# A change to a kernel

A Trainium2 kernel in raw Bass. Each change is traced through the code before it is run; then its result is given, and at the end why.

## The inputs

From the reference program:

~~~python
D_MODEL = 1024
BATCH = 1
SEQ = 512
DEPTH = 2
N_MIXERS = 2
DILATED_GROUPS = ((128, 1), (512, 4), (2048, 16))
N_DIL_GROUPS = len(DILATED_GROUPS)
A_HEADS = 16
A_HEAD_DIM = D_MODEL // A_HEADS
ATTN_BLOCK = 128
ROPE_THETA = 10000.0
GDN_HEADS = 8
GDN_HEAD_DIM = D_MODEL // GDN_HEADS
GDN_WIDTH = GDN_HEADS * GDN_HEAD_DIM
CONV_WIDTH = 4
GDN_CHUNK = 64
N_EXPERTS = 64
TOP_K = 8
N_EXPERT_GROUPS = 8
TOPK_GROUPS = 4
EXPERT_DIM = 256
SHARED_DIM = 256
ROUTED_SCALE = 2.5
MOE_BLOCK = 128
ALPHA = (2 * DEPTH) ** 0.25
BETA = (8 * DEPTH) ** -0.25
LN_EPS = 1e-5
RMS_EPS = 1e-6
kernel_name = "hybrid_dilated_attn_gdn_moe_deepnorm"
~~~

The reference program's inputs, by name, type and shape:

~~~text
x: float32 [1, 512, 1024]
c: float32 [1, 1024]
positions: int32 [1, 512]
ada_w: float32 [2, 2, 1024, 3072]
ada_b: float32 [2, 2, 3072]
ln_g: float32 [2, 2, 1024]
ln_b: float32 [2, 2, 1024]
attn_w_in: float32 [1, 1024, 9216]
attn_w_out: float32 [1, 1024, 1024]
gdn_w_in: float32 [1, 1024, 4112]
gdn_conv_w: float32 [1, 4, 3072]
gdn_a_log: float32 [1, 8]
gdn_dt_bias: float32 [1, 8]
gdn_norm_w: float32 [1, 128]
gdn_w_out: float32 [1, 1024, 1024]
router_w: float32 [2, 1024, 64]
router_bias: float32 [2, 64]
expert_w1: float32 [2, 64, 1024, 256]
expert_w3: float32 [2, 64, 1024, 256]
expert_w2: float32 [2, 64, 256, 1024]
shared_w1: float32 [2, 1024, 256]
shared_w3: float32 [2, 1024, 256]
shared_w2: float32 [2, 256, 1024]
~~~

## The kernel

This version passes the check below. Parts that the changes do not touch are left out, as marked.

~~~python
from contextlib import ExitStack
import numpy as np
import concourse.bass as bass
from concourse import mybir
F32 = mybir.dt.float32
BF16 = mybir.dt.bfloat16
I32 = mybir.dt.int32
U32 = mybir.dt.uint32
ALU = mybir.AluOpType
ACT = mybir.ActivationFunctionType
AX = mybir.AxisListType
P = 128
SEQ, D = 512, 1024
TT = SEQ // P
KT = D // P
# ... lines 16 to 26 left out
GH, GD = 8, 128
CONV = 4
# ... lines 29 to 36 left out
    def sb(self, name, shape, dt=F32):
        return self.ctx.enter_context(self.nc.sbuf_tensor(f"{self.tag}_{name}", shape, dt))
    def ps(self, name, shape, dt=F32):
        return self.ctx.enter_context(self.nc.psum_tensor(f"{self.tag}_{name}", shape, dt))
    def sem(self, name):
        s = self.ctx.enter_context(self.nc.semaphore(f"{self.tag}_{name}"))
        self.sems.append(s)
        return s
# ... lines 45 to 52 left out
    def __init__(self, eng, sem, base=0):
        self.eng, self.sem, self.base, self.n = eng, sem, base, 0
    def do(self, ins):
        ins.then_inc(self.sem, 1)
        self.n += 1
        return ins
# ... lines 59 to 62 left out
def alloc_core(nc, ctx):
    c = Core()
    def sb(name, shape, dt=F32):
        return ctx.enter_context(nc.sbuf_tensor(f"core_{name}", shape, dt))
    c.x = sb("x", [P, TT, D])
    c.hT = sb("hT", [P, KT, SEQ])
    c.ada = sb("ada", [P, 3, D])
    c.c = sb("c", [P, KT])
    c.ident = sb("ident", [P, P])
    c.ones = sb("ones", [P, P])
    c.upper = sb("upper", [P, P])
    return c
def setup_stage(nc, c, A):
    st = Stage(nc, "setup")
    loaded, filled, selected = st.sem("loaded"), st.sem("filled"), st.sem("selected")
    with nc.Block() as block:
# ... lines 79 to 83 left out
        def _(dve):
            nc.vector.memset(c.ident[:], 0.0).then_inc(filled, 1)
            nc.vector.memset(c.upper[:], 1.0).then_inc(filled, 1)
            nc.vector.memset(c.ones[:], 1.0).then_inc(filled, 1)
            dve.wait_ge(loaded, 32)
        @block.gpsimd
        def _(pool):
            pool.wait_ge(filled, 3)
            pool.affine_select(out=c.ident[:], in_=c.ident[:], compare_op=ALU.not_equal, fill=1.0, base=0,
                               pattern=[[-1, P]], channel_multiplier=1).then_inc(selected, 1)
            pool.affine_select(out=c.upper[:], in_=c.upper[:], compare_op=ALU.is_ge, fill=0.0, base=0,
# ... lines 95 to 97 left out
class AdaRows:
    TURNS = 4
    QA = 3 * D // TURNS
# ... lines 101 to 131 left out
    def total(self, pe, i, m, outs):
        half = self.QA // 2
        pe.wait_ge(self.used, self.steps * i + KT * (m + 1) + self.slots)
        for n, out in enumerate(outs):
            last = self.nc.tensor.matmul(out, self.c.ones[:], self.acc[:, m, n * half:(n + 1) * half], start=True, stop=True)
# ... lines 137 to 139 left out
        dve.wait_ge(self.bias_in, 16 * i + 16)
        dve.wait_ge(self.summed, self.n * i + m + 1 + self.n)
        for n, out in enumerate(outs):
            r = self.row[:, m, n * half:(n + 1) * half]
            self.nc.vector.tensor_tensor(r, out[0:1], r, ALU.add).then_inc(self.ready, 1)
    def cols(self, t, i):
        return t[self.first:self.first + self.n, bass.ds(i * self.QA, self.QA)].rearrange("(a m) n -> a m n", a=1)
    def load_bias(self, sp, i):
        sp.wait_ge(self.stored, 16 * i + 16)
        sp.sem_inc(self.asked, 1)
        sp.dma_start(self.row[:], self.cols(self.bias, i)).then_inc(self.bias_in, 16)
    def store(self, sp, i):
        sp.wait_ge(self.ready, 2 * self.n * i + 2 * self.n)
        sp.sem_inc(self.asked, 1)
        sp.dma_start(self.cols(self.rows, i), self.row[:]).then_inc(self.stored, 16)
def norm_stage(nc, c, A, norm, mod, ada_rows=None, h_rows=None, out=None, weights=None):
    direct = mod is not None and ada_rows is None
# ... lines 157 to 163 stand in the diff
    w_used, ada_sum, ada_ready = sem("w_used"), sem("ada_sum"), sem("ada_ready")
    dve_step, var_ready, std_ready = sem("dve_step"), sem("var_ready"), sem("std_ready")
    h_ready, turned, laid = sem("h_ready"), sem("turned"), sem("laid")
    less_ready, xn_ready, pool_step = sem("less_ready"), sem("xn_ready"), sem("pool_step")
    x_ready = [sem(f"x_ready{t}") for t in range(TT)]
    if norm is not None:
        g = st.sb("g", [P, D])
        b = st.sb("b", [P, D])
        gh = st.sb("gh", [P, D])
        bh = st.sb("bh", [P, D])
        stats = st.sb("stats", [P, TT, 2, 6])
        mv = st.sb("mv", [P, TT, 2])
        std = st.sb("std", [P, TT])
# ... lines 177 to 183 stand in the diff
        cb = st.sb("cb", [P, KT, P])
        ada_ps = [st.ps(f"ada{n}", [P, 512]) for n in range(6)]
    if mod is not None:
        h = st.sb("h", [P, TT, D])
        tp = [st.ps(f"tp{n}", [P, 4, P]) for n in range(2)]
        aw = A["ada_w"][mod // 2, mod % 2].rearrange("(p k) n -> p k n", k=KT)
    def row(t, i):
        return t[i // 2, i % 2].rearrange("(a n) -> a n", a=1).partition_broadcast(P)
    with nc.Block() as block:
        @block.sync
        def _(sp):
            if weights is not None:
                if norm is not None:
                    sp.wait_ge(rows_in, 32)
                sp.wait_ge(bias_in, 16)
                weights.load_early(sp)
            if direct:
                for k in range(KT):
                    if k >= SLOTS:
                        sp.wait_ge(w_used, k - SLOTS + 1)
                    sp.dma_start(w[:, k % SLOTS], aw[:, k]).then_inc(w_in[k % SLOTS], 16)
# ... lines 205 to 216 stand in the diff
        def _(act):
            if norm is not None:
                act.dma_start(g[:], row(A["ln_g"], norm)).then_inc(rows_in, 16)
                act.dma_start(b[:], row(A["ln_b"], norm)).then_inc(rows_in, 16)
            if direct:
                act.dma_start(bias[:], row(A["ada_b"], mod)).then_inc(bias_in, 16)
            elif mod is not None:
                act.dma_start(c.ada[:].rearrange("p a n -> p (a n)"),
                              ada_rows[mod].rearrange("(a n) -> a n", a=1).partition_broadcast(P)).then_inc(bias_in, 16)
            if norm is not None:
                act.wait_ge(var_ready, TT)
                nc.scalar.activation(std[:], mv[:, :, 1], ACT.Sqrt, bias=eps[:]).then_inc(std_ready, 1)
                act.wait_ge(less_ready, 1)
                for t in range(TT):
                    nc.scalar.activation(xn[:, t], c.x[:, t], ACT.Identity, scale=std[:, t:t + 1], bias=less[:, t:t + 1])\
                        .then_inc(xn_ready, 1)
            if mod is not None:
                for t in range(TT):
                    for q in range(2):
                        act.wait_ge(turned, 2 * t + q + 1)
                        nc.scalar.copy(c.hT[:, 4 * q:4 * q + 4, t * P:(t + 1) * P], tp[q][:]).then_inc(laid, 1)
                act.wait_ge(laid, 2 * TT)
        @block.vector
        def _(dve):
# ... lines 241 to 243 left out
            if norm is not None:
# ... lines 245 to 256 left out
                dve.wait_ge(rows_in, 32)
            if mod is not None:
                dve.wait_ge(bias_in, 16)
            if norm is not None and mod is not None:
# ... lines 261 to 270 left out
            elif mod is not None:
# ... lines 272 to 281 left out
            if norm is not None:
                for t in range(TT):
                    if t not in on_pool:
# ... lines 285 to 289 left out
            if mod is not None:
                dve.wait_ge(h_ready, TT)
        if norm is not None:
            @block.gpsimd
            def _(pool):
                pool.wait_ge(rows_in, 32)
                for n, t in enumerate(on_pool):
                    pool.wait_ge(xn_ready, t + 1)
                    if mod is not None:
# ... lines 299 to 302 left out
                for t in on_pool:
                    pool.wait_ge(x_ready[t], 1)
        @block.tensor
        def _(pe):
# ... lines 307 to 314 left out
            if mod is not None:
                for t in range(TT):
                    pe.wait_ge(h_ready, t + 1)
                    for q in range(2):
                        if t:
                            pe.wait_ge(laid, 2 * t - 1 + q)
                        for k in range(4):
                            last = nc.tensor.transpose(tp[q][:, k], h[:, t, 4 * q + k::KT], c.ident[:])
                        last.then_inc(turned, 1)
    st.close()
def attention_stage(nc, c, A, ada_rows):
    st = Stage(nc, "attn")
# ... lines 327 to 366 left out
    sem = st.sem
    w_in = [sem(f"w_in{n}") for n in range(SLOTS)]
    proj_done, proj_free = sem("proj_done"), sem("proj_free")
# ... lines 370 to 372 left out
    tp_done, pT_ready, pv_done, o_ready = sem("tp_done"), sem("pT_ready"), sem("pv_done"), sem("o_ready")
# ... lines 374 to 388 left out
    with nc.Block() as block:
        @block.sync
        def _(sp):
            sp.sem_inc(ada.stored, 16)
            with sp.Fori(0, QUADS) as i:
                ada.load_bias(sp, i)
                for n, (g, s) in enumerate(chunks):
                    sp.wait_ge(proj_done, NPROJ * i + 2 * n + 2)
                    sp.sem_inc(turn_seen, 1)
                    sp.dma_start(w[:, n % SLOTS], w_dram[:, :, g, s, bass.ds(i * QF, QF)]).then_inc(w_in[n % SLOTS], 16)
                ada.store(sp, i)
            for n in range(4):
                if n < SLOTS:
                    sp.wait_ge(proj_done, NPROJ * QUADS + 2 * n + 2)
                else:
                    sp.wait_ge(y_done, TT * (n - SLOTS + 1))
                sp.dma_start(w[:, n % SLOTS], wo_dram[:, :, n * QF:(n + 1) * QF]).then_inc(w_in[n % SLOTS], 16)
# ... lines 406 to 418 stand in the diff
                    for half_ in range(2):
                        act.wait_ge(proj_done, NPROJ * i + n + 1 + PC)
                        if s == 2:
                            nc.scalar.copy(v[:, g, 2 * half_:2 * half_ + 2, :],
                                           proj[n % 2][:].rearrange("p (t f) -> p t f", f=QF)).then_inc(proj_free, 1)
                        else:
                            act.wait_ge(rot_done, NROT * i + m + 1)
                            nc.scalar.copy(raw[:, m % 2], proj[n % 2][:]).then_inc(proj_free, 1)
                            act.wait_ge(proj_free, NPROJ * i + n + 3)
                            for d in range(4):
                                e = d ^ 1
                                act.dma_start(swp[32 * d:32 * d + 32, m % 2], raw[32 * e:32 * e + 32, m % 2])\
                                   .then_inc(swp_in[m % 2], 16)
                            m += 1
                        n += 1
                for step in range(UNITS + 1):
                    u = step - 1
                    if u >= 0:
                        act.wait_ge(tp_done, UNITS * i + u + 3)
                        act.wait_ge(pv_done, UNITS * i + u + 1)
                        nc.scalar.copy(probT[:, u % 2], tp[:, 0:6].rearrange("p b q -> p (b q)")).then_inc(pT_ready, 1)
# ... lines 440 to 472 left out
        def _(dve):
# ... lines 474 to 504 left out
            with dve.Fori(0, QUADS) as i:
                ch = Chain(dve, dve_step, DVE_T * i + first)
                m = 0
                for g in range(GROUPS):
                    for s in range(2):
                        for pair in range(2):
                            dve.wait_ge(proj_free, NPROJ * i + 2 * 3 * g + 2 * (s + 1) + pair + 3)
# ... lines 512 to 582 left out
        def _(pe):
# ... lines 584 to 587 left out
            with pe.Fori(0, QUADS) as i:
                n = 0
                for j, (g, s) in enumerate(chunks):
                    pe.wait_ge(w_in[j % SLOTS], 16 * (CH // SLOTS) * i + 16 * (j // SLOTS + 1))
                    for half_ in range(2):
                        pe.wait_ge(proj_free, NPROJ * i + n + 1)
                        if s == 2:
                            for t in range(2 * half_, 2 * half_ + 2):
                                toks = slice(t * P, (t + 1) * P) if g == 0 else slice(t, SEQ, RES)
                                for kk in range(KT):
                                    last = nc.tensor.matmul(proj[n % 2][:, t % 2 * QF:(t % 2 + 1) * QF],
                                                            c.hT[:, kk, toks], w[:, j % SLOTS, kk], start=kk == 0, stop=kk == KT - 1)
                        else:
                            for kk in range(KT):
                                last = nc.tensor.matmul(proj[n % 2][:], w[:, j % SLOTS, kk, half_ * P:(half_ + 1) * P],
                                                        c.hT[:, kk, :], start=kk == 0, stop=kk == KT - 1)
# ... lines 604 to 609 left out
                for step in range(UNITS + 4):
# ... lines 611 to 623 left out
                    if 0 <= u < UNITS:
                        pe.wait_ge(p_ready, UNITS * i + u + 3)
                        pe.wait_ge(pT_ready, UNITS * i + u + 1)
                        for b in range(6):
                            last = nc.tensor.transpose(tp[:, b], prob[:, u % 2, b * P:(b + 1) * P], c.ident[:])
                        last.then_inc(tp_done, 1)
                    u = step - 2
                    if 0 <= u < UNITS:
                        pair, r = u // 8, u // 2 % RES
                        pe.wait_ge(pT_ready, UNITS * i + u + 2)
# ... lines 634 to 642 left out
                    if u >= 0 and u % 2:
# ... lines 644 to 646 left out
                        nc.tensor.transpose(po[:, 0:P], o[:, u // 2 % 2], c.ident[:]).then_inc(oT_done, 1)
# ... lines 648 to 651 left out
                    j = n * TT + t
                    if j >= 2:
                        pe.wait_ge(y_used, j - 1)
                    for kk in range(KT):
                        last = nc.tensor.matmul(proj[j % 2][:, 0:QF], oT[:, kk, t * P:(t + 1) * P], w[:, n % SLOTS, kk],
                                                start=kk == 0, stop=kk == KT - 1)
                    last.then_inc(y_done, 1)
    st.close(gathers=True)
class ExpertWeights:
    EARLY = 3
    def __init__(self, nc, A, l):
        self.nc, self.A, self.l = nc, A, l
        self.st = st = Stage(nc, f"weights{l}")
        self.w13 = st.sb("w13", [P, 4, 2, KT, ED])
        self.w2 = st.sb("w2", [P, 2, 2, D])
        self.rw = st.sb("rw", [P, KT, NE])
        self.rb = st.sb("rb", [P, NE])
# ... lines 669 to 674 stand in the diff
        return self.w13[:, slot, a].rearrange("p k n -> p (k n)")
    def down_slot(self, slot):
        return self.w2[:, slot].rearrange("p k n -> p (k n)")
    def load_up(self, sp, e, slot, done):
        for a, src in enumerate(self.up_dram):
            sp.dma_start(self.up_slot(slot, a), src[:, bass.ds(e, 1)].rearrange("p a n -> p (a n)")).then_inc(done, 16)
    def load_down(self, sp, e, slot, done):
        sp.dma_start(self.down_slot(slot), self.down_dram[:, bass.ds(e, 1)].rearrange("p a n -> p (a n)")).then_inc(done, 16)
    def load_early(self, sp):
        sp.dma_start(self.rw[:], self.A["router_w"][self.l].rearrange("(p k) n -> p k n", k=KT)).then_inc(self.router_in, 16)
        sp.dma_start(self.rb[:], self.A["router_bias"][self.l].rearrange("(a n) -> a n", a=1).partition_broadcast(P))\
            .then_inc(self.router_in, 16)
        for e in range(self.EARLY):
            self.load_up(sp, e, e, self.w13_in[e])
            if e < 2:
                self.load_down(sp, e, e, self.w2_in[e])
def moe_stage(nc, c, A, l, h_rows, y_rows, ew):
    st = Stage(nc, f"moe{l}")
# ... lines 693 to 695 left out
    w13, w2, rw, rb, w13_in, w2_in, router_in = ew.w13, ew.w2, ew.rw, ew.rb, ew.w13_in, ew.w2_in, ew.router_in
    xg = st.sb("xg", [P, 2, D])
# ... lines 698 to 701 left out
    ysb = st.sb("ysb", [P, 2, D])
    acc = st.sb("acc", [P, 2, D])
# ... lines 704 to 732 left out
    before = st.sb("before", [P, P], BF16)
# ... lines 734 to 739 left out
    py = [st.ps(f"py{n}", [P, 512]) for n in range(2)]
# ... lines 741 to 743 left out
    sem = st.sem
    turns_over = sem("turns_over")
    consts = sem("consts")
    sh_in, sh_h, sh_silu, sh_hh, sh_th, sh_hT, sh_y, sh_acc = [sem("sh_" + x) for x in "in h silu hh th hT y acc".split()]
# ... lines 748 to 757 left out
    ov = {x: sem("ov_" + x) for x in
          "w pcol hot idxp idx tx xTa xTd h silu hh th hT y ysb out turn".split()}
# ... lines 760 to 763 left out
    yg = w13[:, 0:2].rearrange("p s a k e -> p (s a k e)").rearrange("p (n k d) -> p n k d", k=YG, d=D)
# ... lines 765 to 768 left out
        for u in range(4):
            step(0, u, FIRST)
        with eng.Fori(1, NE // 4 - 1) as i:
            for u in range(4):
                step(i, u, None)
        for u in range(4):
            step(NE // 4 - 1, u, LAST)
    def further(eng, block):
        total = eng.value_load(ovi[0:1, OVB:OVB + 1], min_val=0, max_val=OVB)
        for lo, hi in ((0, 2), (2, OVB)):
            with eng.If(lo < total):
                with eng.Fori(lo, hi) as j:
                    with eng.If(j < total):
                        block(j)
                eng.sem_inc(turns_over, 1)
    def column(t, e, where):
        return t[:, :, bass.ds(e, 1)] if where is None else t[:, :, e:e + 1]
    with nc.Block() as block:
        @block.sync
        def _(sp):
            for e in range(ew.EARLY, 4):
                ew.load_up(sp, e, e, w13_in[e])
            with sp.Fori(0, NE // 4 - 1) as i:
                for u in range(4):
                    e = 4 * i + u
                    sp.wait_ge(h_done, e + 3)
                    sp.sem_inc(gathering, 1)
                    ew.load_up(sp, e + 4, u, w13_in[u])
                    sp.wait_ge(y_done, e + 3)
                    sp.sem_inc(gathering, 1)
                    ew.load_down(sp, e + 2, u % 2, w2_in[u % 2])
            for e in range(NE - 4, NE - 2):
                sp.wait_ge(y_done, e + 3)
                ew.load_down(sp, e + 2, e % 2, w2_in[e % 2])
            sp.wait_ge(h_done, NE + 1)
            for a, name in enumerate(("shared_w1", "shared_w3")):
                sp.dma_start(ew.up_slot(2, a), A[name][l].rearrange("(p k) n -> p (k n)", k=KT)).then_inc(sh_in, 16)
            sp.wait_ge(y_done, NE + 1)
            sp.dma_start(ew.down_slot(0), A["shared_w2"][l].rearrange("(p k) n -> p (k n)", k=2)).then_inc(sh_in, 16)
            sp.wait_ge(y_done, NE + 2)
            sp.wait_ge(route_ready, 1)
            def block(j):
                e = sp.value_load(ovi[0:1, bass.ds(j, 1)], min_val=0, max_val=NE - 1)
                ew.load_up(sp, e, 0, ov["w"])
                ew.load_down(sp, e, 1, ov["w"])
# ... lines 814 to 825 left out
        def _(act):
            act.wait_ge(lg_done, 1)
            nc.scalar.copy(lgT[:], pr[0:NE, :]).then_inc(lg_ready, 1)
            act.wait_ge(lg_turned, 1)
            nc.scalar.activation(sg[:], pi[:, 0:TT * NE].rearrange("p (t e) -> p t e", e=NE), ACT.Sigmoid).then_inc(sg_ready, 1)
            def turned(k, slot):
                act.wait_ge(tx_done, 2 * k + 2)
                nc.scalar.copy(xT[:, slot, 0:4], tx[0][:]).then_inc(xT_act, 1)
# ... lines 834 to 836 left out
            def step(i, u, where):
                e, b = 4 * i + u, u % 2
                act.wait_ge(th_done, e + 1)
                nc.scalar.copy(hT2[:, b], th[:]).then_inc(hT_ready, 1)
# ... lines 841 to 847 left out
                for n in range(2):
                    nc.scalar.copy(ysb[:, b, half(n)], py[n][:]).then_inc(y_ready, 1)
# ... lines 850 to 854 left out
            def block(j):
                act.wait_ge(ov["tx"], 2 * j + 2)
                nc.scalar.copy(xT[:, 0, 0:4], tx[0][:]).then_inc(ov["xTa"], 1)
# ... lines 858 to 860 left out
                nc.scalar.copy(hT2[:, 0], th[:]).then_inc(ov["hT"], 1)
                act.wait_ge(ov["y"], j + 1)
                for n in range(2):
                    nc.scalar.copy(ysb[:, 0, n * 512:(n + 1) * 512], py[n][:]).then_inc(ov["ysb"], 1)
# ... lines 865 to 867 left out
            for t in range(TT):
# ... lines 869 to 872 left out
                nc.scalar.copy(act_s[:, t % 2, ED:F2], ph[t % 2][:, ED:F2]).then_inc(sh_silu, 1)
                act.wait_ge(sh_th, t + 1)
                nc.scalar.copy(hT2[:, t % 2], th[:]).then_inc(sh_hT, 1)
        @block.gpsimd
        def _(pool):
            pool.iota(ii[:], pattern=[[1, P]], base=0, channel_multiplier=0).then_inc(iota_ready, 1)
            pool.iota(pidx[:, :, 0], pattern=[[P, TT]], base=-SEQ, channel_multiplier=0).then_inc(iota_ready, 1)
            pool.iota(pidx[:, :, 1], pattern=[[0, TT]], base=0, channel_multiplier=1).then_inc(iota_ready, 1)
            pool.memset(before[:], 1.0).then_inc(iota_ready, 1)
            pool.memset(xg[:], 0.0).then_inc(iota_ready, 1)
            pool.wait_ge(iota_ready, 5)
            pool.affine_select(out=before[:], in_=before[:], compare_op=ALU.is_gt, fill=0.0, base=0,
                               pattern=[[1, P]], channel_multiplier=-1).then_inc(iota_ready, 1)
            def gather(b, done):
                pool.indirect_dma_start(xg[:, b], None, h_rows, bass.IndirectOffsetOnAxis(ap=idx[:, b:b + 1], axis=0),
                                        bounds_check=SEQ - 1, oob_is_err=False).then_inc(done, 16)
# ... lines 889 to 894 stand in the diff
            pool.wait_ge(idx_ready, 5)
            pool.wait_ge(tx_done, 2)
            gather(0, xg_in[0])
            def step(i, u, where):
                e, b = 4 * i + u, u % 2
                if where != LAST or u < 1:
                    pool.wait_ge(idx_ready, 2 * e + 7)
                    pool.wait_ge(tx_done, 2 * e + 4)
                    pool.sem_inc(gathering, 1)
                    gather(1 - b, xg_in[1 - b])
                pool.wait_ge(y_ready, 2 * e + 3)
                pool.sem_inc(gathering, 1)
                scatter(b, u, y_out[b])
            for_all_steps(pool, step)
            for b in range(2):
                pool.wait_ge(xg_in[b], 16 * (NE // 2))
# ... lines 911 to 927 left out
        def _(dve):
# ... lines 929 to 977 left out
            for t in range(TT):
                ch.do(nc.vector.tensor_tensor_scan(kth[:, t], c.ones[:, 0:NE], self32[:, t], 0.0, ALU.mult, ALU.add))
# ... lines 980 to 1046 left out
            def further_blocks():
# ... lines 1048 to 1061 left out
                ch.do(nc.vector.tensor_tensor_scan(incl[:], c.ones[:, 0:NE], nov[:], 0.0, ALU.mult, ALU.add))
# ... lines 1063 to 1123 left out
        def _(pe):
            def up(out, xt, ws, done):
                for k in range(KT):
                    last = nc.tensor.matmul(out[:], xt(k), w13[:, ws, :, k], start=k == 0, stop=k == KT - 1)
                last.then_inc(done, 1)
            def turn_h(b, done):
                for k in range(2):
                    last = nc.tensor.transpose(th[:, k], hh[:, b, k::2], c.ident[:])
# ... lines 1132 to 1138 left out
            def turn_x(b, done):
                for n in range(2):
                    for k in range(4):
                        last = nc.tensor.transpose(tx[n][:, k], xg[:, b, 4 * n + k::KT], c.ident[:])
# ... lines 1143 to 1149 left out
            for k in range(KT):
                last = nc.tensor.matmul(pr[0:NE, :], rw[:, k], c.hT[:, k], start=k == 0, stop=k == KT - 1)
            last.then_inc(lg_done, 1)
            pe.wait_ge(lg_ready, 1)
            for t in range(TT):
                last = nc.tensor.transpose(pi[:, t * NE:(t + 1) * NE], lgT[:, t * P:(t + 1) * P], c.ident[0:NE, 0:NE])
# ... lines 1156 to 1183 left out
            def step(i, u, where):
                e, b = 4 * i + u, u % 2
                if where != LAST or u < 1:
                    pe.wait_ge(hot_ready, e + 5)
                    pe.wait_ge(idx_ready, 2 * e + 6)
                    at = (lambda t: num[:, t, bass.ds(e + 3, 1)].rearrange("p a n -> p (a n)")) if where is None else \
# ... lines 1190 to 1206 left out
            def block(j):
# ... lines 1208 to 1218 left out
                pe.wait_ge(ov["hT"], j + 1)
# ... lines 1220 to 1225 left out
            up(ph[0], lambda k: c.hT[:, k, 0:P], 2, sh_h)
            for t in range(TT):
                if t + 1 < TT:
                    if t:
                        pe.wait_ge(sh_silu, 2 * t)
                    up(ph[(t + 1) % 2], lambda k: c.hT[:, k, (t + 1) * P:(t + 2) * P], 2, sh_h)
# ... lines 1232 to 1237 left out
    st.close(gathers=True)
    ew.st.close()
def delta_stage(nc, c, A, ada_rows):
    st = Stage(nc, "gdn")
    HP = 2
    TURNS = GH // HP
# ... lines 1244 to 1247 left out
    W = GH * GD
    TH = TT * GH
# ... lines 1250 to 1252 left out
    raw = st.sb("raw", [P, 2, CONV - 1 + SEQ])
    acc = st.sb("acc", [P, 2, SEQ])
    oT = st.sb("oT", [P, GH, SEQ])
    wab = st.sb("wab", [P, KT, 2 * GH])
    abT = acc[0:2 * GH, 0]
    convw = st.sb("convw", [CONV * 3 * GH, P])
    convT = st.sb("convT", [P, CONV, 3, GH])
    cw = st.sb("cw", [P, CONV, 3, HP])
    nw = st.sb("nw", [P, 1])
    eps = st.sb("eps", [P, 1])
    dtb = st.sb("dtb", [P, GH])
    alog = st.sb("alog", [P, GH])
    soft = st.sb("soft", [P, 5, TT, GH])
    tab = st.sb("tab", [P, 7, TT, GH])
    G_, NGC, NBEG, KD, BE, NBE, GL = range(7)
    cur = st.sb("cur", [P, 7, TT, HP])
    masks = st.sb("masks", [P, 6, P])
    def tiles(name):
        return [st.sb(f"{name}{h}", [P, TT, P]) for h in range(HP)]
    kT, qT, vT, zs, qg, dT, vn, kbe, kdec, vb, M, P0, P1, Q0, Q1, E0, E1, qkT = [
        tiles(x) for x in "kT qT vT zs qg dT vn kbe kdec vb M P0 P1 Q0 Q1 E0 E1 qkT".split()]
    wT = vT
    S = st.sb("S", [P, HP, 2, P])
    ada = AdaRows(nc, c, st, A, (3,), ada_rows, 2)
    pj = [st.ps(f"pj{n}", [P, 512]) for n in range(2)]
    ps = [[st.ps(f"ps{h}{n}", [P, TT, P]) for n in range(3)] for h in range(HP)]
# ... lines 1279 to 1284 stand in the diff
    mask_dram = nc.inline_tensor(table.reshape(P, -1), "delta_masks")
    sem = st.sem
    small_in, abw_in, conv_in = sem("small_in"), sem("abw_in"), sem("conv_in")
    w_in = [sem(f"w_in{n}") for n in range(2)]
    proj_done, proj_free, silu_ready, conv_ready = sem("proj_done"), sem("proj_free"), sem("silu_ready"), sem("conv_ready")
    ab_done, ab_copied, ab_turned, conv_turned = sem("ab_done"), sem("ab_copied"), sem("ab_turned"), sem("conv_turned")
    x_ready, act_small, g_ready, gc_done, kd_arg, tab_ready = (sem("x_ready"), sem("act_small"), sem("g_ready"), sem("gc_done"),
                                                               sem("kd_arg"), sem("tab_ready"))
    k_ln, q_ln, o_ln = sem("k_ln"), sem("q_ln"), sem("o_ln")
    dve_step, conv_step, cur_ready, gb_ready = sem("dve_step"), sem("conv_step"), sem("cur_ready"), sem("gb_ready")
    w_asked = sem("w_asked")
    (gc_row, eg_row, masked, dT_ready, kk_sq, kk_norm, k_rs, kT_ready, q_sq, q_norm, q_rs, qT_ready, k_turned, kbe_ready,
     kdec_ready, kk_done, G_ready, G_turned, M_ready, M_turned, Q_ready, P_ready, E_first, v_turned, vb_ready, qk_done,
     qk_ready, qg_ready) = [sem(x) for x in (
        "gc_row eg_row masked dT_ready k_sq k_norm k_rs kT_ready q_sq q_norm q_rs qT_ready k_turned kbe_ready "
        "kdec_ready kk_done G_ready G_turned M_ready M_turned Q_ready P_ready E_first v_turned vb_ready qk_done "
        "qk_ready qg_ready").split()]
# ... lines 1302 to 1325 left out
    with nc.Block() as block:
        @block.sync
        def _(sp):
            sp.dma_start(wab[:], w_dram[:, :, 4 * W:4 * W + 2 * GH]).then_inc(abw_in, 16)
            sp.sem_inc(ada.stored, 16)
            with sp.Fori(0, TURNS) as i:
                ada.load_bias(sp, i)
                for n, kind in enumerate(order):
                    sp.wait_ge(proj_done, 2 * KINDS * i + 2 * n + 2)
                    sp.sem_inc(w_asked, 1)
                    sp.dma_start(w[:, n % 2], w_dram[:, :, bass.ds(i * PF + kind * W, PF)]).then_inc(w_in[n % 2], 16)
                ada.store(sp, i)
            for n in range(4):
                if n < 2:
                    sp.wait_ge(proj_done, 2 * KINDS * TURNS + 2 * n + 2)
                else:
                    sp.wait_ge(out_done, TT * (n - 1))
                sp.dma_start(w[:, n % 2], wo_dram[:, :, n * PF:(n + 1) * PF]).then_inc(w_in[n % 2], 16)
            sp.wait_ge(ada.stored, 16 * TURNS + 16)
        @block.scalar
        def _(act):
            act.dma_start(convw[:], A["gdn_conv_w"][0].rearrange("j (m p) -> (j m) p", p=P)).then_inc(conv_in, 16)
            act.dma_start(nw[:], A["gdn_norm_w"][0].rearrange("(p a) -> p a", a=1)).then_inc(small_in, 16)
# ... lines 1349 to 1358 stand in the diff
            act.wait_ge(x_ready, 1)
            nc.scalar.activation(soft[:, 1], soft[:, 1], ACT.Exp, scale=-1.0).then_inc(act_small, 1)
# ... lines 1361 to 1373 stand in the diff
                    act.wait_ge(conv_ready, NCONV * i + m + 1)
                    nc.scalar.copy(raw[:, m % 2, CONV - 1:], pj[m % 2][:]).then_inc(proj_free, 1)
                def silu(m, dst):
                    act.wait_ge(conv_ready, NCONV * i + m + 3)
                    nc.scalar.activation(flat(dst), acc[:, m % 2], ACT.Silu).then_inc(silu_ready, 1)
                copy_raw(0), copy_raw(1), silu(0, kT[0]), silu(1, kT[1])
                copy_raw(2), silu(2, qT[0]), copy_raw(3), silu(3, qT[1])
                for h in range(HP):
                    act.wait_ge(kk_norm, 2 * i + h + 1)
                    nc.scalar.activation(E1[h][:], ps[h][1][:], ACT.Ln, bias=eps[:]).then_inc(k_ln, 1)
                copy_raw(4)
                for h in range(HP):
                    act.wait_ge(q_norm, 2 * i + h + 1)
                    nc.scalar.activation(E0[h][:], ps[h][2][:], ACT.Ln, bias=eps[:]).then_inc(q_ln, 1)
                for h in range(HP):
                    act.wait_ge(k_ln, 2 * i + h + 1)
                    nc.scalar.activation(E1[h][:], E1[h][:], ACT.Exp, scale=-0.5).then_inc(k_rs, 1)
# ... lines 1391 to 1401 left out
                for h in range(HP):
                    act.wait_ge(proj_done, 2 * KINDS * i + 6 + h + 5)
                    nc.scalar.activation(flat(zs[h]), pj[h][:], ACT.Silu).then_inc(proj_free, 1)
                for s, (pd, qd) in enumerate(((P1, Q1), (P0, Q0), (P1, None))):
                    for h in range(HP):
# ... lines 1407 to 1409 left out
                        last = nc.scalar.copy(pd[h][:], ps[h][1][:])
                        if qd is not None:
                            last = nc.scalar.copy(qd[h][:], ps[h][2][:])
                        last.then_inc(pw_ready[s], 1)
                for s in range(3):
                    for h in range(HP):
                        act.wait_ge(d_done[s], 2 * i + h + 1)
                        nc.scalar.copy(Q0[h][:], ps[h][1][:]).then_inc(d_ready[s], 1)
                        act.wait_ge(y_done_[s], 2 * i + h + 1)
                        nc.scalar.copy(Q1[h][:], ps[h][2][:]).then_inc(y_ready_[s], 1)
                for h in range(HP):
                    act.wait_ge(w_done, 2 * i + h + 1)
                    nc.scalar.copy(wT[h][:], ps[h][2][:]).then_inc(w_ready, 1)
                for t in range(TT):
                    for h in range(HP):
                        act.wait_ge(vn_done, 2 * TT * i + 2 * t + h + 1)
                        nc.scalar.copy(vn[h][:, t], ps[h][1][:, t]).then_inc(vn_ready, 1)
# ... lines 1427 to 1436 left out
        def _(pool):
            pool.wait_ge(tab_ready, 1)
            with pool.Fori(0, TURNS) as i:
                for j in range(2):
                    ada.load(pool, i, j)
                for h in range(HP):
                    pool.wait_ge(cur_ready, 2 * i + 2)
                    pool.tensor_tensor(Q1[h][:], over_t(c.ones[:]), col(G_, h), ALU.mult).then_inc(gb_ready, 1)
# ... lines 1445 to 1458 left out
                    ada.load(pool, i, j)
                for s, dst in enumerate((P0, P1, P0)):
                    for h in range(HP):
                        pool.wait_ge((e_done[1], e_done[2], y_done_[0])[s], 2 * i + h + 1)
                        if s == 0:
                            pool.wait_ge(pw_done[2], 2 * i + h + 1)
                        pool.tensor_tensor(dst[h][:], M[h][:], over_t(masks[:, LINK + s]), ALU.mult).then_inc(n_ready[s], 1)
                    if s == 0:
                        ada.load(pool, i, 6), ada.load(pool, i, 7)
        @block.vector
        def _(dve):
            ch = Chain(dve, dve_step)
            dve.sem_inc(conv_ready, 2)
            dve.sem_inc(o_ready, 2)
            ada.credits(dve)
            ch.do(nc.vector.memset(raw[:, :, 0:CONV - 1], 0.0))
# ... lines 1475 to 1483 stand in the diff
            nc.vector.scalar_tensor_tensor(out=e, in0=x, scalar=-1.0, in1=x, op0=ALU.mult, op1=ALU.max).then_inc(x_ready, 1)
            dve.wait_ge(act_small, 3)
            nc.vector.tensor_scalar(u, e, 1.0, None, ALU.add).then_inc(x_ready, 1)
            dve.wait_ge(x_ready, 2)
            ch.do(nc.vector.tensor_scalar(fix, u, -1.0, None, ALU.add))
            ch.sync()
            ch.do(nc.vector.tensor_tensor(fix, e, fix, ALU.subtract))
            dve.wait_ge(act_small, 4)
            ch.do(nc.vector.reciprocal(u, u))
            ch.sync()
            ch.do(nc.vector.tensor_tensor(fix, fix, u, ALU.mult))
            ch.sync()
            ch.do(nc.vector.tensor_tensor(fix, fix, ln, ALU.add))
            ch.sync()
            ch.do(nc.vector.scalar_tensor_tensor(out=fix, in0=x, scalar=0.0, in1=fix, op0=ALU.max, op1=ALU.add))
            ch.sync()
            nc.vector.scalar_tensor_tensor(out=tab[:, G_], in0=fix, scalar=-1.0,
# ... lines 1501 to 1507 stand in the diff
            ch.do(nc.vector.tensor_scalar(tab[:, NBE], tab[:, BE], -1.0, None, ALU.mult))
            ch.sync()
            dve.wait_ge(act_small, 7)
            nc.vector.tensor_tensor(tab[:, NBEG], tab[:, NBE], x, ALU.mult).then_inc(tab_ready, 1)
            dve.wait_ge(tab_ready, 1)
            first = ch.n
            with dve.Fori(0, TURNS) as i:
                def conv(m, kind):
                    dve.wait_ge(proj_free, 2 * KINDS * i + m + 3)
                    dve.wait_ge(silu_ready, NCONV * i + m + 1)
                    for j in range(CONV):
                        src, to = raw[:, m % 2, j:j + SEQ], acc[:, m % 2]
                        wj = cw[:, j, kind, m % 2:m % 2 + 1]
                        if j == 0:
                            last = nc.vector.tensor_scalar(to, src, wj, None, ALU.mult)
                        else:
                            last = nc.vector.scalar_tensor_tensor(out=to, in0=src, scalar=wj, in1=to, op0=ALU.mult, op1=ALU.add)
                        if j < CONV - 1:
# ... lines 1526 to 1548 left out
                nc.vector.tensor_scalar(cw[:], convT[:, :, :, bass.ds(HP * i, HP)], 1.0, None, ALU.mult).then_inc(cur_ready, 1)
# ... lines 1550 to 1557 left out
                for h in range(HP):
# ... lines 1559 to 1566 left out
                    nc.vector.tensor_tensor(E0[h][:], Q0[h][:], over_t(c.ident[:]), ALU.add).then_inc(E_first, 1)
# ... lines 1568 to 1596 left out
            for n in range(4):
                for t in range(TT):
                    j = n * TT + t
                    cols = slice(n * PF, (n + 1) * PF)
                    dve.wait_ge(out_done, j + 1)
                    nc.vector.scalar_tensor_tensor(out=acc[:, j % 2, 0:PF], in0=c.ada[:, 2, cols], scalar=1.0,
                                                   in1=pj[j % 2][:, 0:PF], op0=ALU.add, op1=ALU.mult).then_inc(out_used, 1)
                    dve.wait_ge(out_used, j + 1)
                    out.do(nc.vector.scalar_tensor_tensor(out=c.x[:, t, cols], in0=c.x[:, t, cols], scalar=ALPHA,
                                                          in1=acc[:, j % 2, 0:PF], op0=ALU.mult, op1=ALU.add))
                    out.sync()
        @block.tensor
        def _(pe):
            def each(out, lhsT, rhs):
                for t in range(TT):
                    last = nc.tensor.matmul(out[:, t], lhsT(t), rhs(t), start=True, stop=True)
                return last
            def turn(out, src, done):
                for t in range(TT):
                    last = nc.tensor.transpose(out[:, t], src[:, t], c.ident[:])
# ... lines 1617 to 1638 stand in the diff
                    n, h = m // 2, m % 2
                    if h == 0:
                        pe.wait_ge(w_in[n % 2], 32 * i + 16 * (n // 2) + 16)
                    pe.wait_ge(proj_free, 2 * KINDS * i + m + 1)
                    for k in range(KT):
                        last = nc.tensor.matmul(pj[h][:], w[:, n % 2, k, h * P:(h + 1) * P], c.hT[:, k], start=k == 0, stop=k == KT - 1)
                    last.then_inc(proj_done, 1)
                def sum_squares(bank, sq, ready, h, done):
                    pe.wait_ge(ready, 2 * i + h + 1)
                    nc.tensor.matmul(bank[:].rearrange("p t n -> p (t n)"), c.ones[:], flat(sq), start=True, stop=True).then_inc(done, 1)
                def keys(h):
                    pe.wait_ge(kT_ready, 2 * i + h + 1)
                    turn(ps[h][2], kT[h], k_turned)
                    each(ps[h][1], lambda t: kT[h][:, t], lambda t: kT[h][:, t]).then_inc(kk_done, 1)
                def turn_g(h):
                    pe.wait_ge(G_ready, 2 * i + h + 1)
                    turn(ps[h][1], Q1[h], G_turned)
# ... lines 1656 to 1666 left out
                for h in range(HP):
                    pe.wait_ge(gb_ready, 2 * i + h + 1)
                    each(ps[h][0], lambda t: Q1[h][:, t], lambda t: c.upper[:]).then_inc(gc_row, 1)
# ... lines 1670 to 1713 left out
                pe.wait_ge(proj_free, 2 * KINDS * i + 10)
# ... lines 1715 to 1742 left out
            for n in range(4):
                pe.wait_ge(w_in[n % 2], 32 * TURNS + 16 * (n // 2) + 16)
                for t in range(TT):
# ... lines 1746 to 1748 left out
                    else:
                        pe.wait_ge(proj_free, 2 * KINDS * TURNS + 2)
                    for k in range(KT):
                        last = nc.tensor.matmul(pj[j % 2][:, 0:PF], oT[:, k, t * P:(t + 1) * P], w[:, n % 2, k],
                                                start=k == 0, stop=k == KT - 1)
                    last.then_inc(out_done, 1)
    st.close(gathers=True)
def build(nc, A, out):
    h_rows = nc.dram_tensor("h_rows", (SEQ, D), F32).ap()
    y_rows = nc.dram_tensor("y_rows", (SEQ * TOPK, D), F32).ap()
    ada_rows = nc.dram_tensor("ada_rows", (2 * DEPTH, 3 * D), F32).ap()
    with ExitStack() as ctx:
# ... lines 1761 to 1764 left out
        weights = ExpertWeights(nc, A, 0)
        norm_stage(nc, c, A, 0, 1, ada_rows, h_rows=h_rows, weights=weights)
        moe_stage(nc, c, A, 0, h_rows, y_rows, weights)
        norm_stage(nc, c, A, 1, 2, ada_rows)
        delta_stage(nc, c, A, ada_rows)
        weights = ExpertWeights(nc, A, 1)
        norm_stage(nc, c, A, 2, 3, ada_rows, h_rows=h_rows, weights=weights)
        moe_stage(nc, c, A, 1, h_rows, y_rows, weights)
# ... lines 1773 to 1776 left out
def kernel(**inputs):
# ... lines 1778 to 1781 left out
    for name in _INS:
        a = np.ascontiguousarray(inputs[name])
        arrays[f"in_{name}_dram"] = a
        A[name] = nc.dram_tensor(f"in_{name}_dram", a.shape, mybir.dt.from_np(a.dtype), kind="ExternalInput").ap()
    out = nc.dram_tensor("out_dram", (1, SEQ, D), F32, kind="ExternalOutput").ap()
# ... lines 1787 to 1789 left out
~~~

## The check

Each version is built for the chip and then run in the instruction-level simulator with its race detector on. The run must end, and the outputs must be finite and agree with the reference within bounds. A version can fail by a data race, a semaphore race, a deadlock, NaN or inf, wrong values, a read of memory that it has not written, or a refusal by the build. The simulator fills memory that was never written with NaN and refuses most reads of bytes that still belong to an earlier tile.

## Change 1, to the kernel above

~~~diff
--- before.py
+++ after.py
@@ -157,7 +157,7 @@
     st = Stage(nc, f"norm{norm}")
     SLOTS = 2
     sem = st.sem
-    rows_in, x_out, h_out = sem("rows_in"), sem("x_out"), sem("h_out")
+    rows_in, x_out = sem("rows_in"), sem("x_out")
     bias_in = sem("bias_in")
     w_in = [sem(f"w_in{i}") for i in range(SLOTS)]
     spread = sem("spread")
@@ -177,7 +177,7 @@
         less = st.sb("less", [P, TT])
         eps = st.sb("eps", [P, 1])
         xn = st.sb("xn", [P, TT, D])
-        on_pool = (0, 1, 2) if mod is not None else (1,)
+        on_pool = (0, 1) if mod is not None else (1,)
     if direct:
         w = st.sb("w", [P, SLOTS, 3 * D])
         bias = st.sb("bias", [P, 3 * D])
@@ -205,12 +205,10 @@
             for t in range(TT):
                 if h_rows is not None:
                     sp.wait_ge(h_ready, t + 1)
-                    sp.dma_start(h_rows[t * P:(t + 1) * P, :], h[:, t]).then_inc(h_out, 16)
+                    sp.dma_start(h_rows[t * P:(t + 1) * P, :], h[:, t]).then_inc(weights.h_out, 16)
                 if out is not None:
                     sp.wait_ge(x_ready[t], 1)
                     sp.dma_start(out[0, t * P:(t + 1) * P, :], c.x[:, t]).then_inc(x_out, 16)
-            if h_rows is not None:
-                sp.wait_ge(h_out, 16 * TT)
             if out is not None:
                 sp.wait_ge(x_out, 16 * TT)
         @block.scalar
@@ -406,13 +404,13 @@
             sp.wait_ge(ada.stored, 16 * QUADS + 16)
         @block.scalar
         def _(act):
+            act.sem_inc(proj_free, 2)
+            act.sem_inc(pT_ready, 1)
             act.dma_start(pos[:], A["positions"][0].rearrange("(a n) -> a n", a=1).partition_broadcast(P)).then_inc(tables_in, 16)
             act.dma_start(freq[:], table_dram.ap()).then_inc(tables_in, 16)
             act.wait_ge(angle_ready, 2)
             nc.scalar.activation(sin[:], raw[:, 0], ACT.Sin).then_inc(sin_ready, 1)
             nc.scalar.activation(cos[:], raw[:, 1], ACT.Sin, scale=-1.0, bias=halfpi[:]).then_inc(sin_ready, 1)
-            act.sem_inc(proj_free, 2)
-            act.sem_inc(pT_ready, 1)
             with act.Fori(0, QUADS) as i:
                 n = m = 0
                 for g, s in chunks:
@@ -669,6 +667,7 @@
         self.w13_in = [st.sem(f"w13_in{n}") for n in range(4)]
         self.w2_in = [st.sem(f"w2_in{n}") for n in range(2)]
         self.router_in = st.sem("router_in")
+        self.h_out = st.sem("h_out")
         self.up_dram = [A[n][l].rearrange("e (p k) n -> p e (k n)", k=KT) for n in ("expert_w1", "expert_w3")]
         self.down_dram = A["expert_w2"][l].rearrange("e (p k) n -> p e (k n)", k=2)
     def up_slot(self, slot, a):
@@ -889,6 +888,7 @@
             def scatter(b, s, done):
                 pool.indirect_dma_start(y_rows, bass.IndirectOffsetOnAxis(ap=yidx[:, s:s + 1], axis=0), ysb[:, b], None,
                                         bounds_check=SEQ * TOPK - 1, oob_is_err=False).then_inc(done, 16)
+            pool.wait_ge(ew.h_out, 16 * TT)
             for b in range(2):
                 pool.wait_ge(idx_ready, 2 * b + 1)
                 gather(b, xg_in[b])
@@ -1279,6 +1279,7 @@
     r, q = np.arange(P)[:, None], np.arange(P)[None, :]
     below = (q < r) & (q // BASE == r // BASE)
     links = [(r // (2 * b) == q // (2 * b)) & (r // b % 2 == 1) & (q // b % 2 == 0) for b in LEVELS]
+    pre = [ps[0][n][:].rearrange("p t n -> p (t n)") for n in (1, 2)]
     side = [pj[n][:, 0:ada.QA // 2] for n in range(2)]
     table = np.stack([below, below.T] + links + [np.where(r <= q, 0.0, NEG)], 1).astype(np.float32)
     BELOW, ABOVE, LINK, CAUSAL = 0, 1, 2, 5
@@ -1349,10 +1350,11 @@
             act.dma_start(dtb[:], rowp(A["gdn_dt_bias"][0])).then_inc(small_in, 16)
             act.dma_start(alog[:], rowp(A["gdn_a_log"][0])).then_inc(small_in, 16)
             act.dma_start(masks[:], mask_dram.ap().rearrange("p (m n) -> p m n", n=P)).then_inc(small_in, 16)
+            act.sem_inc(proj_free, 2)
             act.wait_ge(ab_done, 1)
-            nc.scalar.copy(abT, pj[0][0:2 * GH, :]).then_inc(ab_copied, 1)
+            nc.scalar.copy(abT, pre[0][0:2 * GH, :]).then_inc(ab_copied, 1)
             act.wait_ge(ab_turned, 1)
-            abv = pj[1][:, 0:2 * TH].rearrange("p (t n) -> p t n", t=TT)
+            abv = pre[1][:, 0:2 * TH].rearrange("p (t n) -> p t n", t=TT)
             nc.scalar.activation(tab[:, BE], abv[:, :, GH:2 * GH], ACT.Sigmoid).then_inc(act_small, 1)
             act.wait_ge(small_in, 64)
             nc.scalar.activation(alog[:], alog[:], ACT.Exp).then_inc(act_small, 1)
@@ -1361,13 +1363,12 @@
             act.wait_ge(x_ready, 2)
             nc.scalar.activation(soft[:, 3], soft[:, 2], ACT.Ln).then_inc(act_small, 1)
             act.wait_ge(gc_done, 1)
-            gcv = pj[1][:, 0:2 * TH].rearrange("p (s t n) -> p s t n", s=2, t=TT)
+            gcv = pre[1][:, 0:2 * TH].rearrange("p (s t n) -> p s t n", s=2, t=TT)
             nc.scalar.activation(soft[:, 0], gcv[:, 0], ACT.Exp).then_inc(act_small, 1)
             nc.scalar.activation(tab[:, GL], gcv[:, 1], ACT.Exp).then_inc(act_small, 1)
             act.wait_ge(kd_arg, 1)
             nc.scalar.activation(tab[:, KD], soft[:, 1], ACT.Exp).then_inc(act_small, 1)
             act.sem_inc(silu_ready, 2)
-            act.sem_inc(proj_free, 2)
             with act.Fori(0, TURNS) as i:
                 def copy_raw(m):
                     act.wait_ge(proj_done, 2 * KINDS * i + m + 5)
@@ -1475,9 +1476,9 @@
             ch.do(nc.vector.memset(eps[:], RMS_EPS))
             dve.wait_ge(small_in, 64)
             dve.wait_ge(conv_turned, 1)
-            ch.do(nc.vector.tensor_copy(convT[:].rearrange("p a b c -> p (a b c)"), pj[0][:, 0:CONV * 3 * GH]))
+            ch.do(nc.vector.tensor_copy(convT[:].rearrange("p a b c -> p (a b c)"), pre[0][:, 0:CONV * 3 * GH]))
             dve.wait_ge(act_small, 1)
-            abv = pj[1][:, 0:2 * TH].rearrange("p (t n) -> p t n", t=TT)
+            abv = pre[1][:, 0:2 * TH].rearrange("p (t n) -> p t n", t=TT)
             x, e, u, ln, fix = [soft[:, n] for n in range(5)]
             ch.do(nc.vector.tensor_tensor(x, abv[:, :, 0:GH], dtb[:].rearrange("p (a n) -> p a n", a=1).broadcast_to([P, TT, GH]), ALU.add))
             ch.sync()
@@ -1501,7 +1502,7 @@
                                            in1=alog[:].rearrange("p (a n) -> p a n", a=1).broadcast_to([P, TT, GH]),
                                            op0=ALU.mult, op1=ALU.mult).then_inc(g_ready, 1)
             dve.wait_ge(act_small, 6)
-            gcv = pj[1][:, 0:2 * TH].rearrange("p (s t n) -> p s t n", s=2, t=TT)
+            gcv = pre[1][:, 0:2 * TH].rearrange("p (s t n) -> p s t n", s=2, t=TT)
             ch.do(nc.vector.tensor_scalar(tab[:, NGC], gcv[:, 0], -1.0, None, ALU.mult))
             ch.sync()
             nc.vector.tensor_tensor(e, gcv[:, 1], tab[:, NGC], ALU.add).then_inc(kd_arg, 1)
@@ -1617,22 +1618,21 @@
                 last.then_inc(done, 1)
             pe.wait_ge(abw_in, 16)
             for k in range(KT):
-                last = nc.tensor.matmul(pj[0][0:2 * GH, :], wab[:, k], c.hT[:, k], start=k == 0, stop=k == KT - 1)
+                last = nc.tensor.matmul(pre[0][0:2 * GH, :], wab[:, k], c.hT[:, k], start=k == 0, stop=k == KT - 1)
             last.then_inc(ab_done, 1)
             pe.wait_ge(ab_copied, 1)
             for t in range(TT):
-                last = nc.tensor.transpose(pj[1][:, t * 2 * GH:(t + 1) * 2 * GH], abT[:, t * P:(t + 1) * P],
+                last = nc.tensor.transpose(pre[1][:, t * 2 * GH:(t + 1) * 2 * GH], abT[:, t * P:(t + 1) * P],
                                            c.ident[0:2 * GH, 0:2 * GH])
             last.then_inc(ab_turned, 1)
             NW = CONV * 3 * GH
             pe.wait_ge(conv_in, 16)
-            nc.tensor.transpose(pj[0][:, 0:NW], convw[:], c.ident[0:NW, 0:NW]).then_inc(conv_turned, 1)
+            nc.tensor.transpose(pre[0][:, 0:NW], convw[:], c.ident[0:NW, 0:NW]).then_inc(conv_turned, 1)
             pe.wait_ge(g_ready, 1)
             pe.wait_ge(act_small, 1)
             gflat = tab[:, G_].rearrange("p t n -> p (t n)")
-            nc.tensor.matmul(pj[1][:, 0:TH], c.upper[:], gflat, start=True, stop=True)
-            nc.tensor.matmul(pj[1][:, TH:2 * TH], c.ones[:], gflat, start=True, stop=True).then_inc(gc_done, 1)
-            pe.wait_ge(tab_ready, 1)
+            nc.tensor.matmul(pre[1][:, 0:TH], c.upper[:], gflat, start=True, stop=True)
+            nc.tensor.matmul(pre[1][:, TH:2 * TH], c.ones[:], gflat, start=True, stop=True).then_inc(gc_done, 1)
             pe.sem_inc(proj_done, 4)
             with pe.Fori(0, TURNS) as i:
                 def proj(m):
~~~

### Trace

1. The diff, in order.
 - `norm_stage`: `h_out` leaves the stage's own semaphores.
 - `on_pool` goes from (0, 1, 2) to (0, 1) when `mod` is set.
 - The `h_rows` stores now increment `weights.h_out`, and SP's closing `wait_ge(h_out, 16 * TT)` goes.
 - `attention_stage`: `sem_inc(proj_free, 2)` and `sem_inc(pT_ready, 1)` move ahead of the table loads and the Sin activations.
 - `ExpertWeights`: a new semaphore `h_out`.
 - `moe_stage`: Pool waits for `ew.h_out` >= 64 before its first gather.
 - `delta_stage`: a new `pre` names banks `ps[0][1]` and `ps[0][2]`. The preamble's matmuls, transposes and reads move there from `pj`. ACT's `proj_free` credit moves to the front, and PE's `wait_ge(tab_ready, 1)` goes.

2. `on_pool`. Tiles 0 and 1 stay on Pool, and tile 2 joins tile 3 under `if t not in on_pool`. Pool's loop is `for n, t in enumerate(on_pool)` with `wait_ge(xn_ready, t + 1)`, so it waits for 1 and then 2. Its end waits cover `x_ready[0]` and `x_ready[1]`. The DVE loop takes tiles 2 and 3 by the same test. The count lines inside both bodies are left out. The printed lines index by `n`, `t` and `x_ready[t]`, none of which assumes three tiles.

3. Attention credits. PE's first projection waits for `proj_free` >= 1 and its second for 2, so both may now run while ACT still computes Sin. They write the PSUM tiles `proj[0]` and `proj[1]`. Sin reads SBUF `raw[:, 0]` and `raw[:, 1]`. Could `raw` be overwritten early? `nc.scalar.copy(raw[:, m % 2], proj[n % 2][:])` comes later on ACT itself, behind its wait for `proj_done` of the third projection; PE starts that one only at `proj_free` >= 3, which needs the `v` copy that ACT issues after both Sins. The `pT_ready` credit lets unit 0 pass `UNITS * i + u + 1` = 1, but the transpose also needs `p_ready` >= 3, which follows the projections. These credits close on the printed lines.

4. Delta banks. `pre[0]` is `ps[0][1]` and `pre[1]` is `ps[0][2]`. Each is [128, 4, 128] fp32, 4 * 128 * 4 = 2048 bytes, one bank. The ab matmul writes `pre[0][0:16, :]`, and ACT copies it after `ab_done`. The transposes write `pre[1][:, 0:64]` after `ab_copied`. The conv transpose writes `pre[0][:, 0:96]`, also after `ab_copied`. The gc matmuls overwrite `pre[1]` only after `g_ready` and `act_small` >= 1, that is after both the DVE read of `abv` and ACT's Sigmoid. Writers and readers keep their earlier ordering, under the new name.

5. Without PE's `tab_ready` wait, can the loop overwrite `pre` while DVE reads `gcv`? The first `proj(0)` and `proj(1)` write `pj[0]` and `pj[1]`, which the preamble no longer touches. `gc_row` writes `ps[h][0]` after `gb_ready`, and Pool produces that only after `tab_ready` and `cur_ready`. `sum_squares` and `keys` write `ps[h][1]` and `ps[h][2]` after the squares or `kT_ready`. The squares need the conv and silu outputs. DVE's conv stands after its own `wait_ge(tab_ready, 1)`, and ACT's silu stands after its three reads of `gcv` and `abv`. The chain covers every reader of `pre`.

6. Delta counters. PE adds 4 to `proj_done` after issuing gc. SP waits for 2, 4 and then 6 for n = 0, 1, 2; ACT's `copy_raw(0)` waits for 5, and thus for the real first projection. `proj(0)` waits for `proj_free` >= 1 and `proj(1)` for 2; both are met by the credit. `proj(2)` waits for 3, given by `copy_raw(0)` after ACT's preamble. The last turn, i = 3, keeps the same offsets. `abT` is `acc[0:16, 0]`; DVE's conv writes it only after `tab_ready`, later than PE's read for the ab transposes. No deadlock follows.

7. The moved `h_out`, first its DRAM side. Four stores give 4 * 16 = 64, and Pool waits for `16 * TT` = 64 before `gather(0, ...)` and `gather(1, ...)`. A total of 64 requires all four stores complete, whatever their order. The semaphore belongs to the weights stage, which closes after the moe stage, so the norm stage's close does not end its life. Each layer makes a new `ExpertWeights`. Every gather is later on Pool, so reads of `h_rows` follow the writes.

8. Its SBUF side. Who reads `h`? `sp.dma_start(h_rows[t * P:(t + 1) * P, :], h[:, t])`. The removed wait was also what kept `h` alive until these reads ended. `h` is `st.sb("h", [P, TT, D])`, 16 KiB per partition, from the norm stage's own context. `st.close()` releases that stage, and `moe_stage` then allocates its tensors from space above the weights, which were allocated before the norm. Is anything else in the norm stage waiting for the stores? ACT waits for `laid`, DVE for `h_ready`, Pool for `x_ready`. None implies a store's completion. The Trainium skill, "DMA: Bandwidth & Descriptors", makes the full completion semaphore the ordering available; end of issue on SP is none. The body of `close` is left out, but nothing printed gives it the weights' semaphore.

9. Do moe writes fall on `h` before 64 is reached? With stacked allocation the norm tensors are `g`, `b`, `gh`, `bh` (16 KiB), small tables, `xn` (16 KiB) and then `h`, from about 32 KiB to 48 KiB above the base. This norm call has `ada_rows`, so `direct` is false and `w` takes no space. The moe tensors start with `xg` (8 KiB), then four lines left out, including `xT` of [P, 2, 8, 128] (8 KiB), then `ysb` and `acc` (8 KiB each). Those alone come to 32 KiB, and the activations add to them; the router's tables go on through the span of `h`.

10. Which of these are written early? Pool runs its iotas, `memset(before...)` and `memset(xg...)` before `wait_ge(ew.h_out, ...)`. ACT writes `lgT` after `lg_done`, then `sg`; DVE then computes the routing tables. None of their waits is on `h_out`. The router loads are separate DMAs issued before the `h` stores, and their completion says nothing of those. Thus only the gathers' consumers are ordered, while routing writes into the released bytes are not ordered after the stores' reads. Exact offsets depend on left-out allocations, but some 16 KiB in the middle of the new stage's space is hard to avoid.

11. Weighing. The attention and delta moves hold, as does the DRAM ordering. The fault met first is the write-after-read on the SBUF bytes of `h`: a store still reading, with routing or constant writes of the next stage nowhere ordered behind it. A detector that judges by ordering would report it even if the copies usually finish in time. The remaining doubt is the hidden layout and the hidden `close`. The forecast is a data race at the start of the first moe stage.

Verdict before the run: it fails with a data race (chance of passing: 30 in 100).

### Result

The version read memory that it had not written, or went out of bounds.

~~~text
RuntimeError: Attempt to read data for sbuf tensor norm0_h (id: 54) accessed memory that's potentially conflicting with
  - moe0_gpad (line 38, 
~~~

## Trying a fix

Steps 8 to 10 found it: `norm0_h` is the store's source, and `moe0_gpad` names a new-stage tensor conflicting with it; the list is cut there. The repair holds `norm_stage` open until `weights.h_out` reaches 64, which also covers every other tensor laid over `h`.

~~~diff
--- before.py
+++ after.py
@@ -210,4 +210,6 @@
                     sp.wait_ge(x_ready[t], 1)
                     sp.dma_start(out[0, t * P:(t + 1) * P, :], c.x[:, t]).then_inc(x_out, 16)
+            if h_rows is not None:
+                sp.wait_ge(weights.h_out, 16 * TT)
             if out is not None:
                 sp.wait_ge(x_out, 16 * TT)
~~~

The four stores give 64, so SP cannot leave the norm block while any of them reads `h`. Both calls with `h_rows` also pass `weights`, and no allocation grows. Pool's later wait for the same total is already met and consumes nothing, so no deadlock follows. The remaining risk is a fault in the attention or delta moves, or in the tile 2 move, that the first one hid; their printed orderings hold, but some lines are left out. Chance of passing: 80 in 100.

The patched version passed the check.

The run confirms that holding the stage open until the stores complete removes the refusal; the patched version was not run on a chip. The patch cures the fault but adds more order than needed. It puts back, on `weights.h_out`, the closing wait that the change removed: SP cannot leave the norm stage while a store is unfinished, so the overlap of the stores with `moe_stage` is given up and Pool's own wait on `ew.h_out` adds nothing. The other hunks of the change stay. Allocating `h` in `ExpertWeights` would also keep its bytes, if space allows. The attention, delta and `on_pool` hunks passed only together.

## Why change 1 failed

The deciding rule is the simulator's refusal of a read whose bytes conflict with another tensor, as the message words it. In the passing kernel, SP's closing wait protected the source. A chip is exposed as well: the Trainium skill, "DMA: Bandwidth & Descriptors", gives only the completion semaphore as ordering, so an early write could corrupt `h_rows` (not run).

The trace in hindsight. Steps 8 to 10 reached the cause. The forecast failed in step 11, which says "a write-after-read on the SBUF bytes of `h`" and picks the data race. It assumed that the race detector would speak first. The check states a separate rule on memory ownership, that the simulator refuses most reads of bytes that still belong to an earlier tile. The message shows that the simulator also refuses the reverse case, a late read of a released tensor whose bytes may conflict with a newer one.

Step 9 also rests on weak numbers. It gives `xT` the shape [P, 2, 8, 128], but no declaration of it is printed. The 32 KiB total for `xg`, `xT`, `ysb` and `acc` therefore rests on an inference from uses. The allocation of `gpad` is not printed either, so the exact partner could not be predicted. The conflict with some moe tensor could. The patched version passed with the rest of the change in place, which agrees with the verdicts of steps 2 to 6. It does not test step 7, because SP's restored wait already orders the stores before every gather.

To carry over. When a DMA's completion wait moves out of the stage that owns its SBUF source, check how long the source stays allocated as well as who reads the destination. If the source is released before that wait, this simulator can report a read that conflicts with another tensor's bytes instead of a data race.
